# A change to a kernel

A Trainium2 kernel in Tile. Each change is traced through the code before it is run; then its result is given, and at the end why.

## The inputs

From the reference program:

~~~python
D_MODEL = 1024
BATCH = 1
SEQ = 1024
DEPTH = 1
HEAD_DIM = 64
W_FOX = (D_MODEL * 3 // 8) // HEAD_DIM * HEAD_DIM
N_HEADS_FOX = W_FOX // HEAD_DIM
CONV_CH = D_MODEL // 4
W_DIL = D_MODEL - W_FOX - CONV_CH
N_HEADS_DIL = W_DIL // HEAD_DIM
DILATION_PAIRS = ((128, 1), (512, 4), (2048, 16))
CONV_K = 31
FFN_CONV_K = 3
D_FF = ((8 * D_MODEL // 3 + 127) // 128) * 128
Q_BLOCK = 128
EPS = 1e-6
OFF_QA = 0
OFF_KA = OFF_QA + W_FOX
OFF_VA = OFF_KA + W_FOX
OFF_FA = OFF_VA + W_FOX
OFF_QB = OFF_FA + N_HEADS_FOX
OFF_KB = OFF_QB + W_DIL
OFF_VB = OFF_KB + W_DIL
OFF_GV = OFF_VB + W_DIL
OFF_GG = OFF_GV + CONV_CH
N_IN = OFF_GG + CONV_CH
kernel_name = 'hybrid_fox_dilated_conformer_convffn'
_first_inputs = setup_inputs
_narrow_inputs = setup_inputs
~~~

The reference program's inputs, by name, type and shape:

~~~text
x: float32 [1, 1024, 1024]
ln1_g: float32 [1, 1024]
w_in: float32 [1, 1024, 2822]
b_forget: float32 [1, 6]
g_out_fox: float32 [1, 384]
g_out_dil: float32 [1, 384]
conv_w: float32 [1, 31, 256]
conv_b: float32 [1, 256]
cnorm_g: float32 [1, 256]
cnorm_b: float32 [1, 256]
w_o: float32 [1, 1024, 1024]
ln2_g: float32 [1, 1024]
w_up: float32 [1, 1024, 5632]
ffn_conv_w: float32 [1, 3, 5632]
ffn_conv_b: float32 [1, 5632]
w_down: float32 [1, 2816, 1024]
g_final: float32 [1024]
~~~

## The kernel

This version passes the check below.

~~~python
from contextlib import ExitStack, nullcontext
import concourse.bass as bass
import concourse.tile as tile
from concourse import mybir
from concourse._compat import with_exitstack
F32 = mybir.dt.float32
F32R = mybir.dt.float32r
BF16 = mybir.dt.bfloat16
AF = mybir.ActivationFunctionType
ALU = mybir.AluOpType
PSUM = bass.MemoryType.PSUM
P = 128
S = 1024
D = 1024
DT = D // P
NT = S // P
HALF = 512
NFOX = 6
NPAIR = 3
DFF = 2816
NFF = DFF // P
EPS = 1e-6
W0, W1, W2, W3 = 1.0, 0.4, 1.4, 2.0
BIG = 1e30
NOUT1 = 8
N2 = 0
FE = (0, 6, 5, 4)
ORD = (1, 6, 7, 5, 4, 2, 3)
PARTS = ((0, 1, 2), (3, 4, 5), (6, 7, 8))
NPR = 9
LAST = 2 * NPR
NL = NFF - LAST
C_LN1, C_LN2, C_GF, C_GFOX, C_GDIL = 0, 8, 16, 24, 27
C_CB, C_CNG, C_CNB, C_CW = 30, 32, 34, 36
C_FW = C_CW + 62
C_FB = C_FW + 3 * 44
C_BF = C_FB + 44
N_PAR = C_BF + NFOX
@with_exitstack
def hybrid_trunk(ctx: ExitStack, tc: tile.TileContext, xT, par, win, wvf, wo, wup, wdn,
                 tri, ident, dtab, outT):
    nc = tc.nc
    V, A, G, T = nc.vector, nc.scalar, nc.gpsimd, nc.tensor
    cp = ctx.enter_context(tc.tile_pool(name="cp", bufs=1))
    wp = ctx.enter_context(tc.tile_pool(name="wp", bufs=4))
    ap_ = ctx.enter_context(tc.tile_pool(name="ap", bufs=16))
    dram = ctx.enter_context(tc.tile_pool(name="dram", bufs=1, space=bass.MemoryType.DRAM))
    A.preload_act_table_set("natural_log_exp_and_others")
    prm = cp.tile([P, N_PAR], F32, name="prm")
    g1c = cp.tile([P, DT], F32, name="g1c")
    A.dma_start(g1c, par[:, C_LN1:C_LN1 + DT])
    A.dma_start(prm, par)
    idf = cp.tile([P, P], F32, name="idf")
    A.dma_start(idf, ident)
    trf = cp.tile([P, P], F32, name="trf")
    A.dma_start(trf, tri)
    idb = cp.tile([P, P], BF16, name="idb")
    mkb = cp.tile([P, P], BF16, name="mkb")
    onf = cp.tile([P, P], F32, name="onf")
    V.memset(onf, 1.0)
    epst = cp.tile([P, 1], F32, name="epst")
    V.memset(epst, EPS)
    def ln_exp_set():
        tc.keep_in_program_order(A.preload_act_table_set("natural_log_exp_and_others"))
    def col(c):
        return prm[:, c:c + 1]
    def act_tile(name, dt=F32R):
        return ap_.tile([P, S], dt, tag="act", name=name, bufs=16)
    def pair_tile(name, shape=None, dt=F32R):
        return ap_.tile(shape or [P, S], dt, tag="pair", name=name, bufs=8)
    def load_w(src, kt, name, hi_eng=None, lo_eng=None):
        with tc.high_priority():
            raw = wp.tile([P, 4, P], F32, tag="raw", name=f"raw_{name}", bufs=2)
            nc.sync.dma_start(raw[:, 0:kt, :], src)
            hi = wp.tile([P, 4, P], F32R, tag="wh", name=f"wh_{name}", bufs=3)
            lo = wp.tile([P, 4, P], F32R, tag="wl", name=f"wl_{name}", bufs=3)
            if hi_eng is G:
                G.tensor_scalar(hi[:, 0:kt], raw[:, 0:kt], 1.0, 0.0, op0=ALU.mult, op1=ALU.add)
            elif hi_eng is V:
                V.tensor_copy(hi[:, 0:kt], raw[:, 0:kt])
            else:
                A.copy(hi[:, 0:kt], raw[:, 0:kt])
            (lo_eng or G).tensor_sub(lo[:, 0:kt], raw[:, 0:kt], hi[:, 0:kt].bitcast(F32))
        return [(hi[:, j, :], lo[:, j, :]) for j in range(kt)]
    def load_chunk(src, kt, name, **kw):
        w = []
        for k0 in range(0, kt, 4):
            n = min(4, kt - k0)
            w += load_w(src[:, k0:k0 + n, :], n, f"{name}_{k0}", **kw)
        return w
    def mm3(ps, w, x, sl, first, last):
        wh, wl = w
        xh, xl = x
        T.matmul(ps, lhsT=wh, rhs=xh[:, sl], start=first, stop=False)
        T.matmul(ps, lhsT=wh, rhs=xl[:, sl], start=False, stop=False)
        T.matmul(ps, lhsT=wl, rhs=xh[:, sl], start=False, stop=last)
    def mm_gen(ps, ws, xs, sl):
        n = len(ws)
        for i in range(n):
            mm3(ps, ws[i], xs[i], sl, i == 0, i == n - 1)
            yield
    def drain(gen):
        for _ in gen:
            pass
    def mm_all(ps, ws, xs, sl):
        drain(mm_gen(ps, ws, xs, sl))
    def colsum(ps, *srcs):
        for n, o in enumerate(srcs):
            T.matmul(ps, lhsT=onf, rhs=o, start=n == 0, stop=n == len(srcs) - 1)
    def rsqrt(out, ps, n_mean, v, t):
        V.tensor_scalar(v, ps, 1.0 / n_mean, EPS, op0=ALU.mult, op1=ALU.add)
        A.activation(t, v, AF.Ln)
        A.activation(out, t, AF.Exp, scale=-0.5)
        V.tensor_mul(t, out, out)
        V.tensor_mul(t, t, v)
        V.tensor_scalar(t, t, -0.5, 1.5, op0=ALU.mult, op1=ALU.add)
        V.tensor_mul(out, out, t)
    HS = [slice(0, HALF), slice(HALF, S)]
    with ExitStack() as cb_:
        bp = cb_.enter_context(tc.tile_pool(name="bp", bufs=1))
        ps1 = cb_.enter_context(tc.tile_pool(name="ps1", bufs=2, space=PSUM))
        def sp_tile(name, shape=None, dt=F32):
            return bp.tile(shape or [P, S], dt, tag="sp", name=name, bufs=4)
        def y_tile(name):
            return bp.tile([P, S], F32, tag="y", name=name, bufs=4)
        def mm_ps(name, n=HALF):
            return ps1.tile([P, HALF], F32, tag="mm", name=name, bufs=2)
        def s_ps(name):
            return ps1.tile([P, HALF], F32, tag="s", name=name, bufs=3)
        def pt_ps(name):
            return ps1.tile([P, HALF], F32, tag="pt", name=name, bufs=2)
        def half_rsqrt(out, ps, n_mean, name):
            v = bp.tile([P, HALF], F32, tag="ph", name=f"{name}v", bufs=2)
            t = bp.tile([P, HALF], F32, tag="pl", name=f"{name}t", bufs=2)
            rsqrt(out, ps, n_mean, v, t)
        w_first = [load_chunk(win[c], 8, f"w{c}", hi_eng=G if c == 12 else None) if False else None
                   for c in ()]
        order = (12, 14, 13, 15)
        xs = []
        acc = bp.tile([P, S], F32, tag="cbA", name="xacc", bufs=1)
        wq = [[], []]
        gps = [[mm_ps("gv0a"), mm_ps("gv0b")], [s_ps("gg0a"), s_ps("gg0b")]]
        sq = None
        for k in range(DT):
            xr = sp_tile(f"xr{k}")
            xh, xl = act_tile(f"xh{k}"), act_tile(f"xl{k}")
            parts = HS if k == 0 else [slice(0, S)]
            for n, sl in enumerate(parts):
                with tc.high_priority():
                    nc.sync.dma_start(xr[:, sl], xT[k][:, sl])
                if k in (0, 4):
                    for c in range(2) if k else (n,):
                        wq[c] += load_w(win[order[c]][:, k:k + 4, :], 4, f"w{order[c]}_{k}", hi_eng=G if k else V)
            for sl in parts:
                A.activation(xh[:, sl], xr[:, sl], AF.Identity, scale=g1c[:, k:k + 1])
                V.scalar_tensor_tensor(xl[:, sl], xr[:, sl], g1c[:, k:k + 1], xh[:, sl].bitcast(F32),
                                       op0=ALU.mult, op1=ALU.subtract)
            xs.append((xh, xl))
            for c in range(2):
                for i in range(2):
                    mm3(gps[c][i], wq[c][k], xs[k], HS[i], k == 0, k == DT - 1)
            if k == 0:
                A.activation(acc, xr, AF.Square)
            else:
                if k % 2 == 1:
                    sq = bp.tile([P, 2, S], F32, tag="VS", name=f"sq{k}", bufs=3)
                A.activation(sq[:, k % 2], xr, AF.Square)
                V.tensor_add(acc, acc, sq[:, k % 2])
        r1b = cp.tile([P, S], F32, tag="rb", name="r1b", bufs=1)
        for i in range(2):
            ps = pt_ps(f"r1ps{i}")
            colsum(ps, acc[:, HS[i]])
            half_rsqrt(r1b[:, HS[i]], ps, D, f"r1{i}")
        V.tensor_copy(idb, idf)
        V.tensor_scalar(mkb, trf, -BIG, BIG, op0=ALU.mult, op1=ALU.add)
        r1c = cp.tile([P, NT], F32, name="r1c")
        rps = pt_ps("r1cps")
        for t in range(NT):
            T.transpose(rps[:, 32 * t:32 * t + 32], r1b[0:32, P * t:P * t + P], idf[0:32, 0:32])
        V.tensor_copy(r1c, rps[:, 0:32 * NT].rearrange("p (t c) -> p t c", c=32)[:, :, 0])
        us = [y_tile(f"gv{c}") for c in range(2)]
        gsg = [y_tile(f"gg{c}") for c in range(2)]
        for i in range(2):
            A.copy(us[0][:, HS[i]], gps[0][i])
            V.tensor_copy(gsg[0][:, HS[i]], gps[1][i])
        V.tensor_mul(us[0], us[0], r1b)
        V.tensor_mul(gsg[0], gsg[0], r1b)
        yc = [bp.tile([P, S], F32, tag=f"yc{c}", name=f"yc{c}") for c in range(2)]
        def gates1():
            for dst, wi in ((us[1], 13), (gsg[1], 15)):
                w = load_chunk(win[wi], 8, f"w{wi}")
                for i in range(2):
                    ps = mm_ps(f"g{wi}_{i}")
                    mm_all(ps, w, xs, HS[i])
                    V.tensor_mul(dst[:, HS[i]], ps, r1b[:, HS[i]])
        def gate_mul(c):
            A.activation(gsg[c], gsg[c], AF.Sigmoid)
            ln_exp_set()
            V.tensor_mul(us[c], us[c], gsg[c])
        wv = []
        for g in range(4):
            raw = sp_tile(f"wvr{g}", [P, 2, 390])
            nc.sync.dma_start(raw, wvf[g])
            hi = pair_tile(f"wvh{g}", [P, 2, 390])
            lo = pair_tile(f"wvl{g}", [P, 2, 390])
            A.copy(hi, raw)
            (G if g % 2 else V).tensor_sub(lo, raw, hi.bitcast(F32))
            wv += [(hi[:, j, :], lo[:, j, :]) for j in range(2)]
        fg = cp.tile([P, NT, NFOX], F32, name="fg")
        VS = [bp.tile([P, NT, 4, 64], F32R, tag="VS", name=f"VS{p}", bufs=3) for p in range(NPAIR)]
        for t in range(NT):
            ps = mm_ps(f"vps{t}")
            sl = slice(P * t, P * t + P)
            for k in range(DT):
                (wh, wl), (xh, xl) = wv[k], xs[k]
                T.matmul(ps[:, 0:390], lhsT=xh[:, sl], rhs=wh, start=k == 0, stop=False)
                T.matmul(ps[:, 0:390], lhsT=xh[:, sl], rhs=wl, start=False, stop=False)
                T.matmul(ps[:, 0:390], lhsT=xl[:, sl], rhs=wh, start=False, stop=k == DT - 1)
            vf = bp.tile([P, 390], F32, tag="ev", name=f"vf{t}", bufs=2)
            A.activation(vf, ps[:, 0:390], AF.Identity, scale=r1c[:, t:t + 1])
            for p in range(NPAIR):
                src = vf[:, P * p:P * p + P].rearrange("p (h d) -> p h d", d=64)
                A.copy(VS[p][:, t, 0::3, :], src)
                G.tensor_sub(VS[p][:, t, 1:3, :], src, VS[p][:, t, 0::3, :].bitcast(F32))
            G.tensor_add(fg[:, t, :], vf[:, 384:390], prm[:, C_BF:C_BF + NFOX])
        def proj_q(pr, out):
            QA, QB = pair_tile(f"QA{pr}"), pair_tile(f"QB{pr}")
            out["Q"] = (QA, QB)
            w = load_chunk(win[pr if pr < 3 else pr + 3], 8, f"wq{pr}")
            for i in range(2):
                ps = mm_ps(f"qps{pr}_{i}")
                yield from mm_gen(ps, w, xs, HS[i])
                qs = bp.tile([P, HALF], F32, tag="ev", name=f"qs{pr}_{i}", bufs=2)
                V.scalar_tensor_tensor(qs, ps, -0.125, r1b[:, HS[i]], op0=ALU.mult, op1=ALU.mult)
                h = HS[i]
                A.copy(QA[0:64, h], qs[0:64])
                A.copy(QB[64:128, h], qs[64:128])
                G.tensor_sub(QA[64:128, h], qs[0:64], QA[0:64, h].bitcast(F32))
                G.tensor_sub(QB[0:64, h], qs[64:128], QB[64:128, h].bitcast(F32))
        def proj_k(pr, out):
            KA = pair_tile(f"KA{pr}")
            if pr in (2, 4):
                kk = bp.tile([P, 2, S], F32R, tag="VS", name=f"KBL{pr}", bufs=3)
                KB, KL = kk[:, 0, :], kk[:, 1, :]
            else:
                KB, KL = pair_tile(f"KB{pr}"), pair_tile(f"KL{pr}")
            out["K"], out["KL"] = (KA, KB), KL
            w = load_chunk(win[pr + 3 if pr < 3 else pr + 6], 8, f"wk{pr}")
            for i in range(2):
                ps = mm_ps(f"kps{pr}_{i}")
                for n, _ in enumerate(mm_gen(ps, w, xs, HS[i])):
                    yield
                    if i == 0 and n == 3:
                        out.pop("late", lambda: None)()
                ks = bp.tile([P, HALF], F32, tag="ev", name=f"ks{pr}_{i}", bufs=2)
                V.tensor_mul(ks, ps, r1b[:, HS[i]])
                h = HS[i]
                A.copy(KA[0:64, h], ks[0:64])
                A.copy(KB[64:128, h], ks[64:128])
                G.tensor_scalar(KA[64:128, h], ks[0:64], 1.0, 0.0, op0=ALU.mult, op1=ALU.add)
                G.tensor_scalar(KB[0:64, h], ks[64:128], 1.0, 0.0, op0=ALU.mult, op1=ALU.add)
                V.tensor_sub(KL[0:64, h], ks[0:64], KA[0:64, h].bitcast(F32))
                V.tensor_sub(KL[64:128, h], ks[64:128], KB[64:128, h].bitcast(F32))
        def proj_v(pr, out):
            VSp = bp.tile([P, NT, 4, 64], F32R, tag="VS", name=f"VS{pr}", bufs=3)
            out["V"] = VSp
            w = load_chunk(win[13 + pr], 8, f"wv{pr}")
            vss = []
            def turn_v(i, vs):
                tp = pt_ps(f"vtp{pr}_{i}")
                for j in range(4):
                    T.transpose(tp[:, P * j:P * j + P], vs[:, P * j:P * j + P], idf)
                src = tp.rearrange("p (t h d) -> p t h d", t=4, d=64)
                hi = VSp[:, 4 * i:4 * i + 4, 0::3, :]
                A.copy(hi, src)
                V.tensor_sub(VSp[:, 4 * i:4 * i + 4, 1:3, :], src, hi.bitcast(F32))
            for i in range(2):
                ps = mm_ps(f"vtps{pr}_{i}")
                yield from mm_gen(ps, w, xs, HS[i])
                vs = bp.tile([P, HALF], F32, tag="ev", name=f"vs{pr}_{i}", bufs=2)
                V.tensor_mul(vs, ps, r1b[:, HS[i]])
                if i == 1:
                    turn_v(0, vss[0])
                vss.append(vs)
            out["late"] = lambda: turn_v(1, vss[1])
        def proj(pr, out):
            yield from proj_q(pr, out)
            if pr >= 3:
                yield from proj_v(pr, out)
            else:
                out["V"] = VS[pr]
            yield from proj_k(pr, out)
        def attention(pr, a, bias, fox, y):
            Q, K, KL, VSp = a["Q"], a["K"], a["KL"], a["V"]
            steps = [(i, h) for i in range(NT // 2) for h in range(2)]
            ws = {}
            def scores(n):
                i, h = steps[n]
                ro = slice(64 * h, 64 * h + 64)
                nm = f"{pr}_{i}_{h}"
                ws[n] = []
                for j in range(2):
                    qi = 2 * i + j
                    nk = P * (qi + 1)
                    qsl = slice(P * qi, nk)
                    w = sp_tile(f"w{nm}_{j}")
                    mn = None
                    for c0 in range(0, nk, HALF):
                        m = min(HALF, nk - c0)
                        ks = slice(c0, c0 + m)
                        ps = s_ps(f"s{nm}_{j}_{c0}")
                        diag = fox and c0 + m == nk
                        T.matmul(ps[:, 0:m], lhsT=Q[h][:, qsl], rhs=K[h][:, ks], start=True, stop=False)
                        T.matmul(ps[:, 0:m], lhsT=Q[h][ro, qsl], rhs=KL[ro, ks], start=False, stop=not diag)
                        if diag:
                            T.matmul(ps[:, m - P:m], lhsT=mkb, rhs=idb, start=False, stop=True)
                        m2 = bp.tile([P, 1], F32, tag="mn", name=f"mn{nm}_{j}_{c0}", bufs=8)
                        b = bias[h][:, ks] if fox else bias[h][:, S - nk + c0:S - nk + c0 + m]
                        V.tensor_tensor_reduce(out=w[:, ks], in0=ps[:, 0:m], in1=b, scale=1.0,
                                               scalar=3.0e38 if mn is None else mn,
                                               op0=ALU.add, op1=ALU.min, accum_out=m2)
                        mn = m2
                    den = bp.tile([P, 1], F32, tag="den", name=f"den{nm}_{j}", bufs=4)
                    A.activation(w[:, 0:nk], w[:, 0:nk], AF.Exp, scale=-1.0, bias=mn, accum_out=den)
                    rd = bp.tile([P, 1], F32, tag="rd", name=f"rd{nm}_{j}", bufs=4)
                    V.reciprocal(rd, den)
                    G.tensor_scalar(w[:, 0:nk], w[:, 0:nk], rd, 1.0, op0=ALU.mult, op1=ALU.mult)
                    ws[n].append(w)
                    yield W0 if n < 2 else W1
            def turn(n, m):
                i, h = steps[n]
                nm = f"{pr}_{i}_{h}_{m}"
                blocks = [(2 * m, 0), (2 * m, 1), (2 * m + 1, 0), (2 * m + 1, 1)]
                if m == i:
                    blocks.pop(2)
                pt = pt_ps(f"pt{nm}")
                for b, (kt, j) in enumerate(blocks):
                    T.transpose(pt[:, P * b:P * b + P], ws[n][j][:, P * kt:P * kt + P], idf)
                w = P * len(blocks)
                ph = bp.tile([P, HALF], F32R, tag="ph", name=f"ph{nm}", bufs=2)
                pl = bp.tile([P, HALF], F32R, tag="pl", name=f"pl{nm}", bufs=2)
                A.copy(ph[:, 0:w], pt[:, 0:w])
                V.tensor_sub(pl[:, 0:w], pt[:, 0:w], ph[:, 0:w].bitcast(F32))
                return ph, pl
            def values(n, m, av, phl):
                i, h = steps[n]
                for kk in range(2):
                    kt = 2 * m + kk
                    vt = VSp[:, kt, 2 * h:2 * h + 2, :].rearrange("p f d -> p (f d)")
                    full = m < i or kk == 0
                    o = av[:, 0:256] if full else av[:, P:256]
                    r = slice(256 * kk, 256 * kk + 256 if full else 384)
                    T.matmul(o, lhsT=vt, rhs=phl[0][:, r], start=kt == 0, stop=False)
                    T.matmul(o, lhsT=vt, rhs=phl[1][:, r], start=False, stop=kt == 2 * i + 1)
            yield from scores(0)
            yield from scores(1)
            for n, (i, h) in enumerate(steps):
                ro = slice(64 * h, 64 * h + 64)
                rx = slice(64 - 64 * h, 128 - 64 * h)
                av = ps1.tile([P, 256], F32, tag="av", name=f"av{pr}_{i}_{h}", bufs=1)
                prev = None
                for m in range(i + 1):
                    cur = turn(n, m)
                    yield W2 if n + 2 < len(steps) else W3
                    if prev is not None:
                        values(n, m - 1, av, prev)
                    prev = cur
                if n + 2 < len(steps):
                    yield from scores(n + 2)
                values(n, i, av, prev)
                tmp = bp.tile([P, 256], F32, tag="yt", name=f"yt{pr}_{i}_{h}", bufs=1)
                A.copy(tmp[ro], av[rx])
                V.tensor_add(y[ro, 256 * i:256 * i + 256], av[ro], tmp[ro])
        def mix(main, fill, units):
            due = 0.0
            for weight in main:
                due += weight * units / (4 * W0 + 12 * W1 + 12 * W2 + 8 * W3)
                while due >= 1:
                    due -= 1
                    next(fill, None)
        at = {pr: {} for pr in range(6)}
        def small(name):
            return cp.tile([P, NT * NFOX], F32, name=name)
        fgv = fg.rearrange("p t h -> p (t h)")
        ab, z, t2, pl_ = small("lf_a"), small("lf_z"), small("lf_t"), small("lf_p")
        V.tensor_scalar(ab, fgv, -1.0, None, op0=ALU.mult)
        V.tensor_tensor(ab, ab, fgv, op=ALU.min)
        A.activation(z, ab, AF.Exp)
        V.tensor_scalar(t2, z, 2.0, None, op0=ALU.add)
        V.reciprocal(t2, t2)
        V.tensor_mul(z, z, t2)
        V.tensor_mul(t2, z, z)
        V.tensor_scalar(pl_, t2, 1.0 / 17, None, op0=ALU.mult)
        for n in (15, 13, 11, 9, 7, 5, 3):
            V.scalar_tensor_tensor(pl_, pl_, 1.0 / n, t2, op0=ALU.add, op1=ALU.mult)
        V.scalar_tensor_tensor(pl_, pl_, 1.0, z, op0=ALU.add, op1=ALU.mult)
        V.tensor_scalar(ab, fgv, 0.0, None, op0=ALU.min)
        V.scalar_tensor_tensor(ab, pl_, -2.0, ab, op0=ALU.mult, op1=ALU.add)
        def decay_sums():
            nn = NT * NFOX
            cps = pt_ps("cps")
            T.matmul(cps[:, 0:nn], lhsT=trf, rhs=ab, start=True, stop=False)
            for t in range(NT - 1):
                n = NT - 1 - t
                T.matmul(cps[:, NFOX * (t + 1):nn].rearrange("p (t h) -> p t h", h=NFOX), lhsT=onf,
                         rhs=ab[:, NFOX * t:NFOX * t + NFOX].rearrange("p (o h) -> p o h", o=1)
                         .broadcast_to([P, n, NFOX]), start=False, stop=t == NT - 2)
            csum = small("lf_c")
            V.tensor_copy(csum, cps[:, 0:nn])
            ctp = pt_ps("ctp")
            T.transpose(ctp[0:nn, 0:P], csum, idf)
            ct = cp.tile([nn, P], F32, name="ct")
            V.tensor_copy(ct, ctp[0:nn, 0:P])
            cd = dram.tile([NT, NFOX, P], F32, name="cd")
            nc.sync.dma_start(cd.rearrange("t h s -> (t h) s"), ct)
            return cd
        def decay(h):
            t = cp.tile([P, S], F32, tag="rb2", name=f"cb{h}", bufs=1) if h % 2 else \
                bp.tile([P, S], F32, tag="cbA", name=f"cb{h}", bufs=1)
            src = st["cd"][:, h, :].rearrange("(o t) s -> o t s", o=1)
            nc.sync.dma_start(t.rearrange("p (t s) -> p t s", s=P), src.broadcast_to([P, NT, P]))
            return t
        def conv_taps(c):
            wc, u, y = C_CW + 31 * c, us[c], yc[c]
            V.tensor_scalar(y, u, col(wc + 30), col(C_CB + c), op0=ALU.mult, op1=ALU.add)
            for d in range(1, 31):
                V.scalar_tensor_tensor(y[:, d:], u[:, 0:S - d], col(wc + 30 - d), y[:, d:],
                                       op0=ALU.mult, op1=ALU.add)
        def conv_norm(i):
            if True:
                ps = pt_ps(f"cmu{i}")
                colsum(ps, yc[0][:, HS[i]], yc[1][:, HS[i]])
                for c in range(2):
                    V.scalar_tensor_tensor(yc[c][:, HS[i]], ps, -1.0 / 256, yc[c][:, HS[i]],
                                           op0=ALU.mult, op1=ALU.add)
                q = [bp.tile([P, HALF], F32, tag="ph" if c else "pl", name=f"cq{i}{c}", bufs=2)
                     for c in range(2)]
                for c in range(2):
                    A.activation(q[c], yc[c][:, HS[i]], AF.Square)
                ps = pt_ps(f"cvar{i}")
                colsum(ps, *q)
                rb = bp.tile([P, HALF], F32, tag="ev", name=f"crb{i}", bufs=2)
                half_rsqrt(rb, ps, 256, f"cr{i}")
                for c in range(2):
                    G.tensor_mul(yc[c][:, HS[i]], yc[c][:, HS[i]], rb)
            for c in range(2) if i else ():
                A.activation(yc[c], yc[c], AF.Silu, scale=col(C_CNG + c), bias=col(C_CNB + c))
            if i:
                ln_exp_set()
        def group_norm(ys, i, name, eng):
            q = [bp.tile([P, HALF], F32, tag=("pl", "ph")[c % 2], name=f"{name}q{i}{c}", bufs=2)
                 for c in range(3)]
            for c in range(3):
                A.activation(q[c], ys[c][:, HS[i]], AF.Square)
            for c in range(1, 3):
                eng.tensor_add(q[0], q[0], q[c])
            ps = pt_ps(f"{name}ps{i}")
            colsum(ps, q[0])
            rb = bp.tile([P, HALF], F32, tag="ev", name=f"{name}r{i}", bufs=2)
            half_rsqrt(rb, ps, 384, f"{name}{i}")
            for c in range(3):
                eng.tensor_mul(ys[c][:, HS[i]], ys[c][:, HS[i]], rb)
        dil_tab = None
        yf, yd = [], []
        yhl = [None] * DT
        def split(dst, src, g=None, parts=(slice(0, S),)):
            if yhl[dst] is None:
                yhl[dst] = act_tile(f"yh{dst}"), act_tile(f"yl{dst}")
            h, l = yhl[dst]
            for sl in parts:
                if g is None:
                    A.copy(h[:, sl], src[:, sl])
                    G.tensor_sub(l[:, sl], src[:, sl], h[:, sl].bitcast(F32))
                else:
                    A.activation(h[:, sl], src[:, sl], AF.Identity, scale=col(g))
                    V.scalar_tensor_tensor(l[:, sl], src[:, sl], col(g), h[:, sl].bitcast(F32),
                                           op0=ALU.mult, op1=ALU.subtract)
        x1 = []
        def x1_tile(e):
            x1.append(pair_tile(f"x1_{e}", dt=F32))
            nc.sync.dma_start(x1[e], xT[e])
        CF = (6, 7, 0, 1, 2)
        def out1(e):
            x1_tile(e)
            w = load_chunk(wo[e][:, 6:8], 2, f"woc_{e}") + load_chunk(wo[e][:, 0:3], 3, f"wof_{e}")
            for i in range(2):
                ps = mm_ps(f"oc_{e}_{i}")
                yield from mm_gen(ps, w, [yhl[k] for k in CF], HS[i])
                V.tensor_add(x1[e][:, HS[i]], ps, x1[e][:, HS[i]])
        gate_mul(0)
        gates1()
        gate_mul(1)
        st = {}
        def fill1():
            yield from proj_q(2, at[2])
            conv_norm(0)
            at[2]["V"] = VS[2]
            yield from proj_k(2, at[2])
            conv_norm(1)
        def fill3():
            yield from proj_q(4, at[4])
            group_norm(yf, 0, "rf", G)
            yield from proj_v(4, at[4])
            group_norm(yf, 1, "rf", G)
            yield from proj_k(4, at[4])
        def last_fill():
            for e in range(3):
                yield from out1(e)
        drain(proj_q(0, at[0]))
        st["cd"] = decay_sums()
        at[0]["V"] = VS[0]
        drain(proj_k(0, at[0]))
        for pr in range(6):
            fox = pr < 3
            y = cp.tile([P, S], F32, tag="rb2", name="y4", bufs=1) if pr == 4 else y_tile(f"y{pr}")
            (yf if fox else yd).append(y)
            if fox:
                bias = [decay(2 * pr), decay(2 * pr + 1)]
            elif pr == 3:
                dil_tab = bp.tile([P, S], F32, tag="cbA", name="dil_tab", bufs=1)
                nc.sync.dma_start(dil_tab, dtab)
                bias = [dil_tab, dil_tab]
            if pr == 1:
                fill = fill1()
            elif pr == 3:
                fill = fill3()
            elif pr < 5:
                fill = proj(pr + 1, at[pr + 1])
            else:
                fill = last_fill()
            mix(attention(pr, at[pr], bias, fox, y), fill, (32, 32, 48, 48, 48, 30)[pr])
            drain(fill)
            if pr == 0:
                for c in range(2):
                    conv_taps(c)
            if pr == 4:
                for c in range(2):
                    split(6 + c, yc[c])
                for c in range(3):
                    split(c, yf[c], C_GFOX + c)
        for i in range(2):
            group_norm(yd, i, "rd", V)
            for c in range(3):
                split(3 + c, yd[c], C_GDIL + c, [HS[i]])
        for e in range(3, NOUT1):
            drain(out1(e))
        for e in range(NOUT1, DT):
            x1_tile(e)
    fp = ctx.enter_context(tc.tile_pool(name="fp", bufs=1, reuse_waits="tile"))
    ps2 = ctx.enter_context(tc.tile_pool(name="ps2", bufs=8, space=PSUM, reuse_waits="tile"))
    def bank(name):
        return ps2.tile([P, HALF], F32, tag="up", name=name, bufs=8)
    def cb_tile(name, shape=None, dt=F32):
        return fp.tile(shape or [P, 2, HALF], dt, tag="cb", name=name, bufs=12)
    def hid_tile(tag, name, shape=None, dt=F32R):
        return fp.tile(shape or [P, S], dt, tag="x", name=name, bufs=4)
    def ur_tile(name, shape=None):
        return fp.tile(shape or [P, S], F32, tag="ur", name=name, bufs=2)
    ring = []
    START = "RwwwwRw"
    def raw_tile(name, shape=None):
        ring.append(START[len(ring)] if len(ring) < len(START) else ring[-7])
        if ring[-1] == "R":
            return wp.tile(shape or [P, 4, P], F32, tag="raw", name=name, bufs=2)
        return fp.tile(shape or [P, 4, P], F32, tag="rw2", name=name, bufs=5)
    def load_res(src, kt, name):
        with tc.high_priority():
            raw = fp.tile([P, 4, P], F32, tag="rw2", name=f"raw_{name}", bufs=5)[:, 0:kt]
            nc.sync.dma_start(raw, src)
            t = cb_tile(f"res_{name}", [P, 2, 4, P], F32R)
            hi, lo = t[:, 0, 0:kt], t[:, 1, 0:kt]
            A.copy(hi, raw)
            G.tensor_sub(lo, raw, hi.bitcast(F32))
        return [(hi[:, j, :], lo[:, j, :]) for j in range(kt)]
    tb = [hid_tile("x", f"tb{k}", [P, 2, HALF], F32) for k in range(4)]
    acc2 = ur_tile("acc2")
    sq2 = ur_tile("sq2", [P, 2, HALF])
    r2b = cp.tile([P, S], F32, tag="rb", name="r2b", bufs=1)
    r2vt = cp.tile([P, 2, HALF], F32, tag="rb2", name="r2vt", bufs=1)
    comb = {}
    def half_pair(name, pool, dt=F32):
        if pool == "a":
            return ap_.tile([P, 2, HALF], dt, tag="act", name=name, bufs=16)
        return cb_tile(name, None, dt)
    def comb_tile(b, k, pool):
        comb[b, k] = half_pair(f"{b}_{k}", pool, F32R)
    def comb_split(b, k, src, eng):
        t = comb[b, k]
        A.copy(t[:, 0, :], src)
        eng.tensor_sub(t[:, 1, :], src, t[:, 0, :].bitcast(F32))
    def wsum(j, src=None, n=4):
        if src is None:
            src = {11: wup[j][:, 0:4], 12: wup[j][:, 4:8],
                   21: wup[NFF + j][:, 0:4], 22: wup[NFF + j][:, 4:8]}
        def tile_(name):
            return raw_tile(f"{name}_{j}")[:, 0:n]
        def block(b):
            t = tile_(f"a{b}")
            nc.sync.dma_start(t, src[b])
            return t
        with tc.high_priority() if j not in (0, 1) else nullcontext():
            a11, a21, a22 = block(11), block(21), block(22)
            s1 = tile_("s1")
            V.tensor_add(s1, a21, a22)
            s2 = tile_("s2")
            V.tensor_sub(s2, s1, a11)
            V.tensor_sub(a21, a11, a21)
            a12 = block(12)
            s4 = tile_("s4")
            V.tensor_sub(s4, a12, s2)
        return {1: a11, 2: a12, 3: s4, 4: a22, 5: s1, 6: s2, 7: a21}
    wod = {}
    def out2(e, i):
        ps = bank(f"o2_{e}_{i}")
        if i == 0 and e < 2:
            w = load_chunk(wo[e][:, 3:6], 3, f"od{e}")
        else:
            if e not in wod:
                wod[e] = load_res(wo[e][:, 3:6], 3, f"od{e}")
            w = wod[e]
        mm_all(ps, w, yhl[3:6], HS[i])
        x_ = x1[e][:, HS[i]]
        V.tensor_add(x_, ps, x_)
        q = sq2[:, e % 2, :] if e else acc2[:, HS[i]]
        A.activation(q, x_, AF.Square)
        if 0 < e < DT - 1:
            (V if e > 4 else G).tensor_add(acc2[:, HS[i]], acc2[:, HS[i]], q)
    def norm2(i):
        ps = bank(f"r2ps{i}")
        colsum(ps, acc2[:, HS[i]], sq2[:, 1, :])
        with tc.high_priority():
            rsqrt(r2b[:, HS[i]], ps, D, r2vt[:, 0, :], r2vt[:, 1, :])
    for e in range(DT):
        out2(e, 0)
    ws0 = wsum(0)
    r1w = load_res(wup[1][:, 0:4], 4, "u1a"), load_res(wup[1][:, 4:8], 4, "u1b")
    for b in ("b11", "b21"):
        for k in range(4):
            comb_tile(b, k, "a")
    g1 = [half_pair(f"g1_{k}", "aacc"[k]) for k in range(4)]
    for e in range(DT):
        out2(e, 1)
        if e == N2:
            norm2(0)
        A.activation(g1[e % 4][:, e // 4, :], x1[e][:, HS[1]], AF.Identity, scale=col(C_LN2 + e))
    for r, b in enumerate(("b11", "b21")):
        for k in range(4):
            V.scalar_tensor_tensor(tb[k][:, r, :], x1[4 * r + k][:, HS[0]], col(C_LN2 + 4 * r + k),
                                   r2b[:, HS[0]], op0=ALU.mult, op1=ALU.mult)
            comb_split(b, k, tb[k][:, r, :], G if k % 2 else V)
    PROD = {1: "b11", 2: "b21", 3: "b22", 4: "t4", 5: "t1", 6: "t2", 7: "t3"}
    FULL = slice(0, HALF)
    def wsplit(j, n, t, nk=4):
        with tc.high_priority():
            hi = wp.tile([P, 4, P], F32R, tag="wh", name=f"wh{j}_{n}", bufs=3)[:, 0:nk]
            lo = wp.tile([P, 4, P], F32R, tag="wl", name=f"wl{j}_{n}", bufs=3)[:, 0:nk]
            A.copy(hi, t)
            G.tensor_sub(lo, t, hi.bitcast(F32))
        return [(hi[:, k, :], lo[:, k, :]) for k in range(nk)]
    def prod(ps, n, w, late=False, x=None):
        x = x or [comb[PROD[n], k] for k in range(4)]
        x = [(t[:, 0, :], t[:, 1, :]) for t in x]
        if late:
            for k in range(4):
                T.matmul(ps, lhsT=w[k][0], rhs=x[k][0], start=k == 0, stop=False)
                T.matmul(ps, lhsT=w[k][1], rhs=x[k][0], start=False, stop=False)
            for k in range(4):
                T.matmul(ps, lhsT=w[k][0], rhs=x[k][1], start=False, stop=k == 3)
            return
        for k in range(len(w)):
            mm3(ps, w[k], x[k], FULL, k == 0, k == len(w) - 1)
    def early(j, ws, w, then=lambda: None):
        X, X2 = bank(f"x{j}"), bank(f"xx{j}")
        prod(X, 1, w[0])
        then()
        prod(X2, 2, w[1])
        return dict(m={1: X, 2: X2}, ws=ws)
    pre = {0: early(0, ws0, [wsplit(0, n, ws0[n]) for n in (1, 2)], lambda: norm2(1)),
           1: early(1, None, r1w)}
    b11, b21 = [[tb[k][:, r, :] for k in range(4)] for r in range(2)]
    b12, b22 = [[g1[k][:, r, :] for k in range(4)] for r in range(2)]
    g2 = [half_pair(f"g2_{k}", "a") for k in range(4)]
    t3, t2 = [[g2[k][:, r, :] for k in range(4)] for r in range(2)]
    r2h = r2b[:, HS[1]]
    COMB = (("t3", "aacc"), ("t2", "cccc"), ("b22", "cccc"), ("t1", "aaaa"), ("t4", "aacc"))
    for b, pools in COMB:
        for k in range(4):
            comb_tile(b, k, pools[k])
    for k in range(4):
        (G if k % 2 else V).tensor_sub(t3[k], b22[k], b12[k])
    for k in range(4):
        V.tensor_mul(t3[k], t3[k], r2h)
        G.tensor_mul(b22[k], b22[k], r2h)
    for k in range(4):
        V.tensor_add(t2[k], t3[k], b11[k])
        comb_split("t3", k, t3[k], V)
    t1, t4 = b12, b21
    for k in range(4):
        V.tensor_sub(t1[k], b22[k], t2[k])
        G.tensor_sub(t4[k], t2[k], b21[k])
        comb_split("b22", k, b22[k], G)
        comb_split("t2", k, t2[k], V)
    for k in range(4):
        comb_split("t1", k, t1[k], V)
    for k in range(4):
        comb_split("t4", k, t4[k], V if k % 2 else G)
    free = {"a": 0, "c": 0}
    place = {("b11", k): "a" for k in range(4)} | {("b21", k): "a" for k in range(4)}
    for b, pools in COMB:
        place |= {(b, k): pools[k] for k in range(4)}
    def slot_tile(name, shape, dt=F32):
        pool = max(free, key=lambda p: free[p])
        assert free[pool] > 0
        free[pool] -= 1
        if pool == "a":
            return ap_.tile(shape, dt, tag="act", name=name, bufs=16), pool
        return cb_tile(name, shape, dt), pool
    def x_tile(name):
        return fp.tile([P, 2, HALF], F32, tag="x", name=name, bufs=4)
    td = [dram.tile([P, 7, HALF], F32, tag=f"td{p}", name=f"td{p}") for p in range(NPR)]
    hd = [dram.tile([P, S], F32, tag=f"hd{p}", name=f"hd{p}") for p in range(NL)]
    def up(j, pre=None, order=ORD, then=lambda n: None):
        ws = pre["ws"] if pre else wsum(j)
        urg, urv = ur_tile(f"urg{j}"), ur_tile(f"urv{j}")
        sc = cp.tile([P, 2, HALF], F32, tag="rb2", name=f"sc{j}", bufs=1)
        u1, u2 = sc[:, 0, :], sc[:, 1, :]
        h0, h1, g0, g1 = urv[:, HS[0]], urv[:, HS[1]], urg[:, HS[0]], urg[:, HS[1]]
        M = dict(pre["m"]) if pre else {}
        rules = [
            (1, (), lambda: A.copy(u1, M[1])),
            (5, (), lambda: A.copy(h1, M[5])),
            (2, (0,), lambda: V.tensor_add(g0, M[2], u1)),
            (6, (0,), lambda: V.tensor_add(u2, M[6], u1)),
            (7, (3,), lambda: V.tensor_add(h0, M[7], u2)),
            (5, (1, 4), lambda: V.tensor_add(u2, u2, h1)),
            (5, (5,), lambda: V.tensor_add(h1, h1, h0)),
            (4, (6,), lambda: V.tensor_sub(h0, h0, M[4])),
            (3, (5,), lambda: V.tensor_add(g1, M[3], u2)),
        ]
        done = set()
        def evict():
            for n, (m, need, f) in enumerate(rules):
                if n not in done and m in M and done.issuperset(need):
                    f()
                    done.add(n)
        for n in (7, 6, 3, 5, 4) if pre else order:
            w = wsplit(j, n, ws[n])
            M[n] = bank(f"m{n}_{j}")
            prod(M[n], n, w, late=j == 0)
            evict()
            then(n)
            if later:
                later.pop(0)()
        assert len(done) == len(rules)
        gate(j, urg, urv)
    cvs, later = {}, []
    def gate(j, urg, urv):
        cg = cp.tile([P, S], F32, tag="rb", name=f"cg{j}", bufs=1)
        cvs[j] = x_tile(f"cv{j}")
        cv = cvs[j].rearrange("p i s -> p (i s)")
        for ur, cc, ch in ((urg, cg, j), (urv, cv, NFF + j)):
            wc = C_FW + 3 * ch
            A.activation(cc, ur, AF.Identity, scale=col(wc + 2), bias=col(C_FB + ch))
            for d in (1, 2):
                V.scalar_tensor_tensor(cc[:, d:], ur[:, 0:S - d], col(wc + 2 - d), cc[:, d:],
                                       op0=ALU.mult, op1=ALU.add)
        A.activation(cg, cg, AF.Silu)
        V.tensor_mul(cv, cv, cg)
        if j >= LAST:
            nc.sync.dma_start(hd[j - LAST], cv)
        elif j % 2:
            p, b1, b2 = j // 2, cvs.pop(j - 1), cvs.pop(j)
            b11, b12, b21, b22 = b1[:, 0], b1[:, 1], b2[:, 0], b2[:, 1]
            ta, tb = x_tile(f"ta{p}"), x_tile(f"tb{p}")
            t2, t3, t1, t4 = ta[:, 0], ta[:, 1], tb[:, 0], tb[:, 1]
            later.extend([lambda: None] * 4 + [
                lambda: G.tensor_sub(t3, b22, b12),
                lambda: nc.sync.dma_start(td[p][:, 0, :], b11),
                lambda: (G.tensor_sub(t1, b12, b11), nc.sync.dma_start(td[p][:, 5:7, :], b2)),
                lambda: G.tensor_add(t2, t3, b11),
                lambda: G.tensor_sub(t4, t2, b21),
                lambda: nc.sync.dma_start(td[p][:, 1:3, :], ta),
                lambda: nc.sync.dma_start(td[p][:, 3:5, :], tb),
            ])
    hc = {}
    jobs = [(g, n, p) for g in range(len(PARTS)) for n in ORD for p in PARTS[g]]
    loaded = {}
    def feed():
        while jobs and sum(free.values()):
            g, n, p = jobs.pop(0)
            i = ORD.index(n)
            c = (i + 1) // 2
            if (p, c) not in loaded:
                t = loaded[p, c] = x_tile(f"tr{p}_{c}")
                if c:
                    nc.sync.dma_start(t, td[p][:, 2 * c - 1:2 * c + 1, :])
                else:
                    nc.sync.dma_start(t[:, 0], td[p][:, 0, :])
            src = loaded[p, c][:, (i + 1) % 2 if c else 0]
            t, pool = slot_tile(f"hc{p}_{n}", [P, 2, HALF], F32R)
            hc[p, n] = t, pool
            A.copy(t[:, 0, :], src)
            (V if (i + p) % 2 else G).tensor_sub(t[:, 1, :], src, t[:, 0, :].bitcast(F32))
    def release(n):
        for k in range(4):
            free[place[PROD[n], k]] += 1
        feed()
    up(0, pre[0])
    pre[1]["ws"] = wsum(1)
    up(1, pre[1])
    for j in range(2, NFF - 1):
        up(j)
    up(NFF - 1, then=release)
    ln_exp_set()
    us_ = [ur_tile(f"u2_{m}", [P, 2, HALF]) for m in range(2)]
    for g, prs in enumerate(PARTS):
        nk = len(prs)
        k0 = 2 * prs[0]
        for m in range(4):
            ka, kb = slice(k0, k0 + nk), slice(k0 + nk, k0 + 2 * nk)
            ws = wsum(f"d{g}_{m}", {11: wdn[m][:, ka], 12: wdn[m][:, kb],
                                    21: wdn[m + 4][:, ka], 22: wdn[m + 4][:, kb]}, nk)
            u2 = us_[m // 2][:, m % 2, :]
            c11, c12, c21, c22 = [x1[m + 4 * r][:, HS[i]] for r in range(2) for i in range(2)]
            for n in ORD:
                w = wsplit(f"d{g}_{m}", n, ws[n], nk)
                ps = bank(f"d{n}_{g}_{m}")
                prod(ps, n, w, x=[hc[p, n][0] for p in prs])
                with tc.high_priority():
                    if n == 1 and g == 0:
                        A.copy(u2, ps)
                    for c in {1: (c11, u2), 2: (c11,), 3: (c12,), 4: (), 5: (c12, c22), 6: (u2,), 7: (c21, c22)}[n]:
                        if (n, g) != (1, 0) or c is not u2:
                            V.tensor_add(c, ps, c)
                    if n == 4:
                        V.tensor_sub(c21, c21, ps)
                if m == 3:
                    for p in prs:
                        free[hc[p, n][1]] += 1
                    feed()
            if g == len(PARTS) - 1:
                for c in (c12, c21, c22):
                    G.tensor_add(c, c, u2)
    def late_tile(name, shape, dt=F32):
        return ap_.tile(shape, dt, tag="act", name=name, bufs=16)
    hlast = []
    for j in range(NL):
        raw = x_tile(f"hr{j}").rearrange("p i s -> p (i s)")
        nc.sync.dma_start(raw, hd[j])
        hh, hl = (slot_tile(f"h{n}{j}", [P, S], F32R)[0] for n in "hl")
        hlast.append((hh, hl))
        for h in HS:
            A.copy(hh[:, h], raw[:, h])
            (G if j % 2 else V).tensor_sub(hl[:, h], raw[:, h], hh[:, h].bitcast(F32))
    wl_ = []
    for e in range(DT):
        wt = slot_tile(f"wl{e}", [P, 2, 4, P], F32R)[0]
        raw = raw_tile(f"rl{e}")[:, 0:NL]
        nc.sync.dma_start(raw, wdn[e][:, LAST:NFF, :])
        A.copy(wt[:, 0, 0:NL], raw)
        (G if e % 2 else V).tensor_sub(wt[:, 1, 0:NL], raw, wt[:, 0, 0:NL].bitcast(F32))
        wl_.append([(wt[:, 0, k, :], wt[:, 1, k, :]) for k in range(NL)])
    QW, QN = 256, S // 256
    def finish(q, fa, sq):
        qsl = slice(QW * q, QW * q + QW)
        ps = bank(f"fps{q}")
        colsum(ps[:, 0:QW], fa[:, 0, :], sq)
        rf_ = fa[:, 1, :]
        rsqrt(rf_, ps[:, 0:QW], D, fa[:, 2, :], fa[:, 3, :])
        for g in range(2):
            o = slot_tile(f"fo{q}_{g}", [P, 4, QW])[0]
            for e4 in range(4):
                x_ = x1[4 * g + e4][:, qsl]
                if e4 < 3 - (g and q == QN - 1):
                    V.scalar_tensor_tensor(o[:, e4, :], x_, col(C_GF + 4 * g + e4), rf_,
                                           op0=ALU.mult, op1=ALU.mult)
                else:
                    G.tensor_mul(o[:, e4, :], x_, rf_)
            nc.sync.dma_start(outT[4 * g:4 * g + 4, :, qsl].rearrange("e p s -> p e s"), o)
    todo = None
    assert sum(free.values()) == 12
    free.update(a=12, c=8)
    for q in range(QN):
        qsl = slice(QW * q, QW * q + QW)
        fa = slot_tile(f"fa{q}", [P, 4, QW])[0]
        fs = slot_tile(f"fs{q}", [P, 4, QW])[0]
        facc = fa[:, 0, :]
        dl = []
        for e in range(DT):
            dl.append(bank(f"dl{q}_{e}"))
            if q == 0:
                for k in range(NL - 1):
                    mm3(dl[e][:, 0:QW], wl_[e][k], hlast[k], qsl, k == 0, False)
        for e in range(DT):
            ps = dl[e][:, 0:QW]
            for k in range(NL - 1 if q == 0 else 0, NL):
                mm3(ps, wl_[e][k], hlast[k], qsl, k == 0, k == NL - 1)
            x_ = x1[e][:, qsl]
            with tc.high_priority() if q == QN - 1 else nullcontext():
                V.tensor_add(x_, ps, x_)
                sq = facc
                if e > 0:
                    sq = fs[:, e % 4, :]
                A.activation(sq, x_, AF.Square)
                if 0 < e < DT - 1:
                    (V if q == QN - 1 and e > 5 else G).tensor_add(facc, facc, sq)
            if e % 4 == 3 or (q, e) == (QN - 1, DT - 2):
                A.activation(x_, x_, AF.Identity, scale=col(C_GF + e))
            if e == FE[q] and todo is not None:
                finish(*todo)
        todo = (q, fa, sq)
    finish(*todo)
def kernel(x, ln1_g, w_in, b_forget, g_out_fox, g_out_dil, conv_w, conv_b, cnorm_g, cnorm_b,
           w_o, ln2_g, w_up, ffn_conv_w, ffn_conv_b, w_down, g_final):
    import numpy as np
    import concourse.bacc as bacc
    from concourse.bass_utils import run_bass_kernel_spmd
    def arr(a):
        return np.asarray(a, dtype=np.float32)
    def cols(v):
        return arr(v).reshape(-1, P).T
    def chunks(w):
        k, n = w.shape
        return np.ascontiguousarray(w.reshape(k // P, P, n // P, P).transpose(2, 1, 0, 3))
    wi = arr(w_in)[0]
    blocks = [wi[:, 0:384], wi[:, 384:768], wi[:, 1158:1542], wi[:, 1542:1926],
              wi[:, 2310:2566], wi[:, 2566:2822], wi[:, 1926:2310]]
    win = chunks(np.concatenate(blocks, axis=1))
    wvf = np.ascontiguousarray(wi[:, 768:1158].reshape(4, 2, P, 390).transpose(0, 2, 1, 3))
    wo = chunks(arr(w_o)[0])
    wup = chunks(arr(w_up)[0])
    wdn = chunks(arr(w_down)[0])
    order = [2 * p + r for g in PARTS for r in range(2) for p in g] + list(range(LAST, NFF))
    wdn = np.ascontiguousarray(wdn[:, :, order, :])
    par = np.concatenate([
        cols(ln1_g), cols(ln2_g), cols(g_final), cols(g_out_fox), cols(g_out_dil),
        cols(conv_b), cols(cnorm_g), cols(cnorm_b),
        arr(conv_w)[0].T.reshape(2, P, 31).transpose(1, 0, 2).reshape(P, 62),
        arr(ffn_conv_w)[0].T.reshape(44, P, 3).transpose(1, 0, 2).reshape(P, 132),
        cols(ffn_conv_b),
        np.broadcast_to(arr(b_forget)[0], (P, NFOX)),
    ], axis=1)
    xT = np.ascontiguousarray(arr(x)[0].T.reshape(DT, P, S))
    idx = np.arange(P)
    tri = (idx[:, None] <= idx[None, :]).astype(np.float32)
    delta = (S - P) + idx[:, None] - np.arange(S)[None, :]
    mult = ((delta >= 0) & (delta <= 128)).astype(np.int64) \
        + ((delta >= 0) & (delta <= 512) & (delta % 4 == 0)) \
        + ((delta >= 0) & (delta <= 2048) & (delta % 16 == 0))
    dtab = np.where(mult > 0, -np.log(np.maximum(mult, 1)), BIG).astype(np.float32)
    ins = dict(xT=xT, par=np.ascontiguousarray(par), win=win, wvf=wvf, wo=wo, wup=wup, wdn=wdn,
               tri=tri, ident=np.eye(P, dtype=np.float32), dtab=dtab)
    nc = bacc.Bacc("TRN2", target_bir_lowering=False, num_devices=1)
    aps = {k: nc.dram_tensor(f"in_{k}", v.shape, F32, kind="ExternalInput").ap() for k, v in ins.items()}
    aps["outT"] = nc.dram_tensor("outT", (DT, P, S), F32, kind="ExternalOutput").ap()
    with tile.TileContext(nc) as tc:
        hybrid_trunk(tc, **aps)
    r = run_bass_kernel_spmd(nc, [{f"in_{k}": v for k, v in ins.items()}], core_ids=[0])
    return np.ascontiguousarray(r.results[0]["outT"].reshape(D, S).T).reshape(1, S, D)
~~~

## The check

Each version is built for the chip and then run in the instruction-level simulator with its race detector on. The run must end, and the outputs must be finite and agree with the reference within bounds. A version can fail by a data race, a semaphore race, a deadlock, NaN or inf, wrong values, a read of memory that it has not written, or a refusal by the build. The simulator fills memory that was never written with NaN and refuses most reads of bytes that still belong to an earlier tile. Tile gives a tile its slot at its first write; tiles of one tag take their slots in the order in which the code first writes them, while other ready work may be reordered; a deadlock over slots is found when the kernel is built.

## Change 1, to the kernel above

~~~diff
--- before.py
+++ after.py
@@ -773,7 +773,7 @@
             b11, b12, b21, b22 = b1[:, 0], b1[:, 1], b2[:, 0], b2[:, 1]
             ta, tb = x_tile(f"ta{p}"), x_tile(f"tb{p}")
             t2, t3, t1, t4 = ta[:, 0], ta[:, 1], tb[:, 0], tb[:, 1]
-            later.extend([lambda: None] * 4 + [
+            later.extend([lambda: None] * 5 + [
                 lambda: G.tensor_sub(t3, b22, b12),
                 lambda: nc.sync.dma_start(td[p][:, 0, :], b11),
                 lambda: (G.tensor_sub(t1, b12, b11), nc.sync.dma_start(td[p][:, 5:7, :], b2)),
~~~

### Trace

1. The single hunk raises the no-op padding in `later.extend` from 4 to 5. The list grows from 11 to 12 entries per odd j < LAST. It shifts when the deferred writes of `ta`, `tb` (tag "x", pool `fp`, `bufs=4`) and the stores to `td[p]` are traced. No shapes, banks or operands change.

2. Pops: `if later: later.pop(0)()` runs once per product in `up`. `up(0)` and `up(1)` have 5 products each with the list empty. `up(j)` for j ≥ 2 has `len(ORD)` = 7 products. `gate(j)` comes after the loop and extends the list when j is odd and j < `LAST` = 18.

3. Does the list drain before the next extend? `gate(1)` adds 12. `up(2)` pops 7 and `up(3)` pops the other 5, with 2 spare, then `gate(3)` extends an empty list. The middle trip, `gate(9)`, is drained in the same way by `up(10)` and `up(11)`. The last, `gate(17)` (p = 8), is drained by `up(18)` and `up(19)`. The capacity of 14 covers 12, so no entry is dropped.

4. Are all `td` stores traced before their reads? `feed()` is first called through `then=release` in `up(21)`. `td[8]` is fully stored in `up(19)`. Tile therefore records each store ahead of the load `nc.sync.dma_start(t, td[p][:, 2 * c - 1:2 * c + 1, :])`. This closes.

5. Position of each entry in the passing version (4 no-ops), for p = 0:
   - `up(2)` pops 4 no-ops, then `G.tensor_sub(t3, b22, b12)` (first write of `ta0`), then the store of `b11`, then `G.tensor_sub(t1, b12, b11)` (first write of `tb0`) with the store of `b2`.
   - `gate(2)` first writes `cv2` by `A.activation(cc, ur, ...)`.
   - `up(3)` pops `t2`, `t4` and the two stores.
   - The first-write order in tag "x" is cv0, cv1, ta0, tb0, cv2.

6. Position after the change:
   - `up(2)` pops 5 no-ops, then `t3` (pop 6, `ta0`) and the `b11` store (pop 7).
   - `gate(2)` first writes `cv2`.
   - `up(3)` pop 1 is `t1`, the first write of `tb0`.
   - The order becomes cv0, cv1, ta0, cv2, tb0.

7. Slots of tag "x" in the old order. The four `tb[k]` from `hid_tile` are freed after the `comb_split("t4", ...)` reads. cv0, cv1, ta0 and tb0 then fill the 4 slots. cv2 needs a release. cv0 (`b1`) is last read by `G.tensor_add(t2, t3, b11)`, which writes `ta0`, a tile that already has a slot. That add depends on nothing in `gate(2)`, so it can run early as ready work, cv0 is freed and cv2 gets the slot. The passing version resolves on that path.

8. Slots in the new order. cv0, cv1, ta0 and cv2 take the 4 slots, since tiles of one tag are first written in code order. tb0 needs a fifth. Can any of the four be released without tb0?
   - cv0: it is read by `G.tensor_sub(t1, b12, b11)`, the very instruction that first writes `tb0` (`t1 = tb[:, 0]`). It stays held.
   - cv1 (`b2`): it is read by `G.tensor_sub(t4, t2, b21)`, with `t4 = tb[:, 1]`, a write into `tb0`. It stays held.
   - ta0: `t2 = ta[:, 0]` is read by the same `t4` instruction, so the store `td[p][:, 1:3, :]` alone does not free it.
   - cv2: it is popped in `gate(3)` as `b1` of p = 1, and read by `G.tensor_sub(t3, b22, b12)`, which needs cv3 and ta1. Both are later tiles of tag "x", first written after tb0. It stays held.
   Every holder waits on tb0 and tb0 waits on a holder, so the cycle is closed.

9. Could reordering avoid it? tb0 would have to be first written before cv2. The stated rule fixes first writes within a tag to code order, and cv2's write in `gate(2)` precedes pop 1 of `up(3)`. The cycle does not depend on timing. It arises at p = 0 and would recur for each later p, for example cv16, cv17, ta8, cv18, tb8. At p = 8 alone, cv18 is freed by `nc.sync.dma_start(hd[j - LAST], cv)`, but that pair is never reached.

10. Remaining places. The data dependencies among t1 to t4 keep their order in the list, so values would be unchanged. The `bank` tag and the tags "ur", "rb" and "rb2" see the same allocation sequence as before. SBUF use does not grow.

11. Weighing. The only fault found is the slot cycle in tag "x" with `bufs=4`, first at p = 0, between tb0's first write and the holders cv0, cv1, ta0 and cv2. It holds on every schedule. A deadlock over slots is found at build time, ahead of any simulated access. The forecast is a deadlock.

Verdict before the run: it deadlocks (chance of passing: 6 in 100).

### Result

The version deadlocked.

~~~text
DeadlockException: Deadlock detected!
Tile tb0_6433 (needed by I-6628, InstTensorTensor from kernel.py::779) is waiting for a slot of tag 'x' of pool 'fp' (bufs=4); all of that tag's slots are held by cv0_6301, cv1_6423, cv2_6583, ta0_6432.
Tile urg4_6771 (needed by I-6883, InstTensorTensor from kernel.py::732) is waiting for a slot of tag 'ur' of pool 'fp' (bufs=2); all of that tag's slots are held by urv3_6608, urv4_6772.
Tile sc5_6931 (needed by I-6949, InstTensorCopy from kernel.py::730) is waiting for a slot of tag 'rb2' of pool 'cp' (bufs=1); all of that tag's slots are held by sc4_6773.
Tile a12_7_7247 (needed by I-7248, InstDMACopy from kernel.py::599) is waiting for a slot of tag 'raw' of pool 'wp' (bufs=2); all of that tag's slots are held by a11_7_7236, a12_6_7089.
Tile m3_5_7052 (needed by I-7053, InstMatmult from kernel.py::94) is waiting for a slot of tag 'up' of pool 'ps2' (bufs=8); all of that tag's slots are held by m1_5_6936, m2_4_6870, m2_5_7034, m3_4_6889, m4_5_7015, m5_5_6994, m6_5_6956, m7_5_6975.
Tile wh6_7_7132 (needed by I-7134, InstTensorCopy from kernel.py::657) is waiting for a slot of tag 'wh' of pool 'wp' (bufs=3); all of that tag's slots are held by wh5_3_7048, wh6_1_7096, wh6_6_7114.
Tile a22_7_7240 (needed by I-7241, InstDMACopy from kernel.py::599) is waiting for a slot of tag 'rw2' of pool 'fp' (bufs=5); all of that tag's slots are held by a21_6_7080, a21_7_7238, a22_6_7082, s1_6_7084, s4_6_7091.
If the tiles on a line above must be live at the same time, raise bufs= for their tag or give some of them another tag.
  line 956, in kernel: with tile.TileContext(nc) as tc:
~~~

## Trying a fix

Step 8 found it: the message's tb0_6433, needed by I-6628, finds tag 'x' (bufs=4) held by cv0_6301, cv1_6423, cv2_6583, ta0_6432. A repair must first write `tb` within the seventh pop, before cv2; exchanging `t1` with the `b11` store does so and keeps five no-ops.

~~~diff
--- before.py
+++ after.py
@@ -776,6 +776,6 @@
             later.extend([lambda: None] * 5 + [
                 lambda: G.tensor_sub(t3, b22, b12),
+                lambda: (G.tensor_sub(t1, b12, b11), nc.sync.dma_start(td[p][:, 5:7, :], b2)),
                 lambda: nc.sync.dma_start(td[p][:, 0, :], b11),
-                lambda: (G.tensor_sub(t1, b12, b11), nc.sync.dma_start(td[p][:, 5:7, :], b2)),
                 lambda: G.tensor_add(t2, t3, b11),
                 lambda: G.tensor_sub(t4, t2, b21),
~~~

The first writes return to cv0, cv1, ta0, tb0, cv2. cv0's last readers, the `t2` add and the `b11` store, need no new slot, so cv2 can follow. The list still has 12 entries against 14 pops, and every store precedes its load. The later `b11` store holds cv0 until `up(3)`, but the passing version's `t2` add already did. A hidden scheduling cycle remains a small risk; a pass is likely. Chance of passing: 92 in 100.

The patched version passed the check.

The run confirms that exchanging the two entries ends the slot cycle under five no-ops; the patched version was not run on a chip. The patch cures the fault for the check. It gives up the delay of `t1` and the `b2` store, which stay at pop 7, and moves the `b11` store two pops later than in the passing kernel. "A repair must" is too strong: the message also offers a larger `bufs=` or another tag.

## Why change 1 failed

The rule is Tile's: tiles of one tag are first written in code order, and a slot is released only after the last use of the tile that holds it. In the passing kernel, 4 no-ops made `t1` the seventh pop, so its first write came before `gate(2)`. `cv2` then waited only for a slot whose remaining readers needed no further tile of tag "x".

On a chip. The build stops while the instructions are being ordered, so no program exists and nothing reaches a chip.

The trace in hindsight. The forecast was right. Step 8 decided it, building on the order in step 6. One example is off: step 9 offers p = 8 as a recurrence of the cycle, yet its own later sentence shows that cv18 is freed there by the store to `hd`, so the cycle could recur only for p = 1 to 7. The counts hold: 11 to 12 entries, 7 pops per `up` from `up(2)` on, 14 pops before the next extend. Step 9 rested on the stated first-write rule for a tag, and the result agrees with it. The recurrence for later p was not run, since the build stops at p = 0. The patched version passed with the padding still at 5, so it was the place of `t1` in the list, and not its length, that mattered.

To carry over. When a change can move the first write of one tile past that of another tile of its tag, list the first writes of each affected tag in the new code order. Check that, once `bufs` slots are full, some holder can be released without the tile that is waiting or any tile of the tag that is first written after it.
